# A change to a kernel

A Trainium2 kernel in Tile for eight cores. Each change is traced through the code before it is run; then its result is given, and at the end why.

## The inputs

From the reference program:

~~~python
D_MODEL = 1024
BATCH = 1
SEQ = 2048
DEPTH = 2
DEC_BATCH = 1
DEC_SEQ = 256
PAST_LEN = 128
N_MIXERS = 2
N_ATTN_LAYERS = (DEPTH + 1) // 2
N_FNET_LAYERS = DEPTH // 2
DA_HEADS = 8
DA_HEAD_DIM = D_MODEL // DA_HEADS // 2
DA_V_DIM = 2 * DA_HEAD_DIM
FN_GROUPS = 8
FN_GROUP_DIM = D_MODEL // FN_GROUPS
Q_BLOCK = 128
EPS = 1e-6
SUBLN_EPS = 1e-5
LAMBDA_STD = 0.1
kernel_name = "diffattn_fnet_interleaved_encoder"
_drawn_inputs = setup_float32
def setup_float32(seed: int = 0) -> dict:
    key = jax.random.key(0)
    ks = jax.random.split(key, 16)
    D = D_MODEL
    na, nf = N_ATTN_LAYERS, N_FNET_LAYERS
    nrm = jax.random.normal
    return {
        "x_prompt": nrm(ks[0], (BATCH, SEQ, D), jnp.float32),
        "x_sample": nrm(ks[1], (DEC_BATCH, DEC_SEQ, D), jnp.float32),
        "attn_norm": 1.0 + 0.01 * nrm(ks[2], (na, D), jnp.float32),
        "attn_w_in": nrm(ks[3], (na, D, 4 * D), jnp.float32) * D ** -0.5,
        "attn_lambda_q1": LAMBDA_STD * nrm(ks[4], (na, DA_HEAD_DIM), jnp.float32),
        "attn_lambda_k1": LAMBDA_STD * nrm(ks[5], (na, DA_HEAD_DIM), jnp.float32),
        "attn_lambda_q2": LAMBDA_STD * nrm(ks[6], (na, DA_HEAD_DIM), jnp.float32),
        "attn_lambda_k2": LAMBDA_STD * nrm(ks[7], (na, DA_HEAD_DIM), jnp.float32),
        "attn_subln": 1.0 + 0.01 * nrm(ks[8], (na, DA_V_DIM), jnp.float32),
        "attn_w_out": nrm(ks[9], (na, D, D), jnp.float32) * D ** -0.5,
        "fnet_norm": 1.0 + 0.01 * nrm(ks[10], (nf, D), jnp.float32),
        "fnet_w_in": nrm(ks[11], (nf, D, 2 * D), jnp.float32) * D ** -0.5,
        "fnet_w_out": nrm(ks[12], (nf, D, D), jnp.float32) * D ** -0.5,
        "final_norm": 1.0 + 0.01 * nrm(ks[13], (D,), jnp.float32),
    }
def setup_float32(seed=0):
    import zlib
    import numpy as np
    out = dict(_drawn_inputs(seed))
    spreads = {}
    factors = {'attn_norm': 5.878,
     'attn_lambda_k1': 3.78,
     'attn_lambda_q2': 3.988,
     'attn_subln': 8.0,
     'fnet_norm': 8.0,
     'final_norm': 5.483}
    for name, (base, spread) in spreads.items():
        noise = np.random.default_rng([zlib.crc32(name.encode()), seed]).standard_normal(out[name].shape)
        drawn = base * np.exp(spread * noise) if base else spread * noise
        out[name] = __import__('jax').numpy.asarray(drawn.astype(out[name].dtype))
    for name, factor in factors.items():
        out[name] = (out[name] * factor).astype(out[name].dtype)
    return out
def setup_inputs():
    return {k: jnp.asarray(v).astype(jnp.bfloat16) for k, v in setup_float32(0).items()}
~~~

## The kernel

This version passes the check below.

~~~python
import numpy as np
import concourse.bass as bass
from concourse import mybir
from concourse.libnrt import PhysicalAddress
from concourse.replica_groups import logical_to_physical_core_id, get_dma_mask_from_physical
F32, F16, BF = mybir.dt.float32, mybir.dt.float16, mybir.dt.bfloat16
ALU = mybir.AluOpType
AF = mybir.ActivationFunctionType
GROUPS = [list(range(8))]
S = 2048
SS = 256
T = S + SS
D = 1024
KT = 8
OWN = 288
def input_shard_spec():
    return {}
def _tables():
    k2 = np.arange(128)
    ang = 2 * np.pi * np.outer(k2, k2) / 128
    cs = np.concatenate([np.cos(ang), np.sin(ang)], 1) / 16.0
    csn = np.stack([cs, -cs], 1)
    s = np.arange(1024)
    m = np.arange(512)
    ae = 2 * np.pi * (np.outer(s, 2 * m) % 2048) / 2048
    ao = 2 * np.pi * (np.outer(s, 2 * m + 1) % 2048) / 2048
    df = np.stack([np.cos(ae), np.sin(ae), np.cos(ao), np.sin(ao)], 1) / 64.0
    df = df.reshape(8, 128, 4, 512).transpose(1, 0, 2, 3)
    ny = ((-1.0) ** np.arange(128) / 64.0).reshape(128, 1)
    s2 = np.arange(256)
    a2 = 2 * np.pi * (np.outer(s2, s2) % 256) / 256
    sc = 8.0 / np.sqrt(256.0 * 128.0)
    ds = np.stack([np.cos(a2), -np.sin(a2)], 1) * sc
    ds = ds.reshape(2, 128, 2, 256).transpose(1, 0, 2, 3)
    slopes = np.repeat((8.0 * 2.0 ** -(np.arange(8) + 1.0))[:, None], 128, 1)[:, :, None]
    f16 = lambda a: np.ascontiguousarray(a).astype(np.float16)
    return dict(csn=f16(csn), df=f16(df), ny=f16(ny), ds=f16(ds),
                slopes=np.ascontiguousarray(slopes).astype(np.float32),
                idh=np.eye(128, dtype=np.float16),
                m32=np.ascontiguousarray((np.arange(128)[:, None] % 32 == np.arange(128)[None, :] % 32) / 1024.0).astype(np.float32))
def kernel(tc, ins, outs):
    nc = tc.nc
    ENG = mybir.EngineType
    with tc.manual_schedule(engines={ENG.PE, ENG.DVE, ENG.Activation, ENG.SP, ENG.Pool}):
        _body(tc, ins, outs)
def _body(tc, ins, outs):
    nc = tc.nc
    from contextlib import ExitStack
    ENG = mybir.EngineType
    tb = {k: nc.inline_tensor(v, name="tab_" + k) for k, v in _tables().items()}
    PSUM = bass.MemoryType.PSUM
    xp, xs = ins["x_prompt"], ins["x_sample"]
    w_in = ins["attn_w_in"]
    pid_a = nc.scalar.partition_id()
    pid_g = nc.gpsimd.partition_id()
    def after(dma, inst, reason):
        tc.add_manual_dep(dma.ins, inst.ins.name, mybir.DependencyInfo(mybir.DependencyClass.Sync, mybir.DependencyReason.DATA), reason=reason)
    def opened(outs_, sems):
        x = tc.collective(replica_groups=GROUPS, shared_outs=outs_, sems=sems)
        return x, x.__enter__()
    def a2a(cc, k, dst, src):
        inc = cc.remote_dma_broadcast_einops(dst[:], src[:], remote_sem=cc.sems[k], rearrange="R P S F -> S P R F")
        cc.wait_inc(cc.sems[k], inc, acquire=[dst[:]])
    with ExitStack() as es, nc.allow_non_contiguous_dma(reason="small loads"):
        per = es.enter_context(tc.sbuf_pool(name="per", bufs=1))
        att = es.enter_context(tc.sbuf_pool(name="att", bufs=1))
        ones_bf = per.tile([128, 128], BF, name="ones_bf")
        nc.vector.memset(ones_bf[:], 1.0)
        ones_f = per.tile([128, 128], F32, name="ones_f")
        nc.vector.memset(ones_f[:], 1.0)
        nhalf = per.tile([128, 18], F32, name="nhalf")
        nc.vector.memset(nhalf[:], -0.5)
        epsx = per.tile([128, 1], F32, name="epsx")
        nc.vector.memset(epsx[:], 1e-6)
        idh = per.tile([128, 128], F16, name="idh")
        idb = per.tile([128, 128], BF, name="idb")
        qT = att.tile([128, T], F16, name="qT")
        kT = att.tile([128, T], F16, name="kT")
        V = att.tile([128, 18, 129], F16, name="V")
        zg = att.tile([128, 18, 128], F16, name="zg")
        bias = att.tile([128, 3968], F16, name="bias")
        xown = per.tile([128, KT, OWN], BF, name="xown")
        slope = per.tile([128, 1], F32, name="slope")
        neglam = per.tile([128, 1], F32, name="neglam")
        gsub = per.tile([128, 1], F32, name="gsub")
        gf = per.tile([128, KT], F32, name="gf")
        gab = per.tile([128, KT], BF, name="gab")
        gfb = per.tile([128, KT], BF, name="gfb")
        gsb = per.tile([128, 1], BF, name="gsb")
        lamv = per.tile([128, 4, 64], BF, name="lamv")
        rc = per.tile([128, 18], F32, name="rc")
        rch = per.tile([128, 18], F32, name="rch")
        rsS = per.tile([128, SS], F32, name="rsS")
        send1 = per.tile([128, 8, OWN], F16, name="send1")
        xw = es.enter_context(tc.sbuf_pool(name="xw", bufs=1))
        xT = xw.tile([128, KT, T], BF, name="xT")
        wg = xw.tile([128, KT, 4, 128], F16, name="wg")
        late = es.enter_context(tc.sbuf_pool(name="late", bufs=1, reuse_waits="tile"))
        wo = late.tile([128, KT, D], BF, name="wo")
        wo_src = ins["attn_w_out"][0].rearrange("(t p) c -> p t c", p=128)
        wi_src = ins["fnet_w_in"][0].rearrange("(t p) c -> p t c", p=128)
        with tc.tile_pool(name="aps", bufs=1, space=PSUM) as ap, tc.sbuf_pool(name="atw", bufs=1, reuse_waits="tile") as aw:
            big = lambda: ap.tile([128, 1024], F32, name="sp", bufs=3)
            bank = lambda shape=(128, 512), dt=F32: ap.tile(list(shape), dt, name="ob", bufs=2)
            rs = aw.tile([128, S], F32, name="rs")
            def load_w(eng, pid, j):
                wb = aw.tile([128, KT, 128], BF, name="wb%d" % j, tag="ost", bufs=2)
                eng.dma_start(out=wb[:], in_=w_in[0, :, bass.ds(pid * 128 + j * 1024, 128)].rearrange("(t p) c -> p t c", p=128))
                return wb
            wbs = {}
            nc.gpsimd.dma_start(out=slope[:], in_=tb["slopes"][bass.ds(pid_g, 1), :, :].rearrange("a p o -> (a p) o"))
            nc.scalar.dma_start(out=gab[:], in_=ins["attn_norm"][0].rearrange("(t p) -> p t", p=128))
            for j in (1, 0):
                wbs[j] = load_w(nc.scalar, pid_a, j)
            nc.scalar.preload_act_table_set("natural_log_exp_and_others")
            for o, n in ((0, 256), (256, 256), (512, 512), (1024, 512), (1536, 512)):
                nc.sync.dma_start(out=xT[:, :, o:o + n], in_=xp[0, o:o + n, :], transpose=True)
            pid_s = nc.sync.partition_id()
            nc.sync.dma_start(out=xT[:, :, 2048:2304], in_=xs[0], transpose=True)
            wbs[3] = load_w(nc.sync, pid_s, 3)
            for i, nm in enumerate(("attn_lambda_q1", "attn_lambda_k1", "attn_lambda_q2", "attn_lambda_k2")):
                nc.sync.dma_start(out=lamv[:, i, :], in_=ins[nm][0:1, :].to_broadcast([128, 64]))
            nc.sync.dma_start(out=gsb[:], in_=ins["attn_subln"].rearrange("o p -> p o"))
            nc.sync.dma_start(out=idh[:], in_=tb["idh"][:])
            nc.sync.dma_start(out=gfb[:], in_=ins["fnet_norm"][0].rearrange("(t p) -> p t", p=128))
            bm = aw.tile([128, 2, 128], F16, name="bm", tag="y", bufs=2)
            nc.gpsimd.iota(bm[:, 0], pattern=[[-1, 128]], base=0, channel_multiplier=1, allow_small_or_imprecise_dtypes=True)
            nc.gpsimd.iota(bm[:, 1], pattern=[[1, 128]], base=0, channel_multiplier=-1, allow_small_or_imprecise_dtypes=True)
            nc.gpsimd.iota(bias[:, 0:1920], pattern=[[-1, 1920]], base=1920, channel_multiplier=1, allow_small_or_imprecise_dtypes=True)
            nc.gpsimd.iota(bias[:, 2048:3968], pattern=[[1, 1920]], base=128, channel_multiplier=-1, allow_small_or_imprecise_dtypes=True)
            nc.vector.tensor_tensor(bias[:, 1920:2048], bm[:, 0], bm[:, 1], op=ALU.max)
            nc.gpsimd.memset(V[:, :, 128:129], 1.0)
            warm = aw.tile([128, 512], BF, name="warm", tag="sqj", bufs=2)
            nc.vector.memset(warm[:], 0.0)
            wp = bank()
            for i in range(9):
                nc.tensor.matmul(wp[:], ones_bf[:], warm[:], start=True, stop=True)
            kq0, k12 = big(), big()
            kp = [kq0[:, 0:512], k12[:, 0:512], k12[:, 512:1024], None]
            qp0 = kq0[:, 512:1024]
            sqs = {}
            sss = {}
            def proj(out, j, o, n, ts=range(KT)):
                for t in ts:
                    nc.tensor.matmul(out, wg[:, t, j, :], xT[:, t, o:o + n], start=t == 0, stop=t == KT - 1)
            def fold_w(eng, j):
                eng.tensor_mul(wg[:, :, j, :], wbs[j][:], gab[:].unsqueeze(2).to_broadcast([128, KT, 128]))
            def squares(ci, o, n, tags=("pt", "pt")):
                if n == 512:
                    lo, hi = [aw.tile([128, 4, 512], BF, name="sq%d" % i, tag=tags[i], bufs=7 if tags[i] == "pt" else 3) for i in range(2)]
                else:
                    sq = aw.tile([128, KT, n], BF, name="sqS", tag="p", bufs=3)
                    lo, hi = sq[:, 0:4, :], sq[:, 4:8, :]
                nc.vector.tensor_mul(lo[:, 0:4, :], xT[:, 0:4, o:o + n], xT[:, 0:4, o:o + n])
                nc.scalar.activation(hi[:, 0:3, :], xT[:, 4:7, o:o + n], AF.Square)
                nc.gpsimd.tensor_mul(hi[:, 3, :], xT[:, 7, o:o + n], xT[:, 7, o:o + n])
                sqs[ci] = (lo, hi)
            def rstd(ci, n, out):
                ss = bank()
                i = 0
                for part in sqs[ci]:
                    for t in range(4):
                        nc.tensor.matmul(ss[:, :n], ones_bf[:], part[:, t, :], start=i == 0, stop=i == 7)
                        i += 1
                def act():
                    nc.scalar.activation(out, ss[:, :n], AF.Ln, scale=1.0 / D, bias=epsx[:, 0:1])
                    nc.scalar.activation(out, out, AF.Exp, scale=-0.5)
                return act
            def columns(src, b0, nb):
                sc = bank((128, 16))
                for b in range(nb):
                    nc.tensor.matmul(sc[:, b:b + 1], src[0:1, 128 * b:128 * b + 128], ones_f[0:1, 0:1], start=True, stop=True)
                nc.vector.tensor_copy(rc[:, b0:b0 + nb], sc[:, :nb])
                nc.gpsimd.tensor_scalar(rch[:, b0:b0 + nb], rc[:, b0:b0 + nb], scalar1=0.5, scalar2=None, op0=ALU.mult)
            def k_out(ci, ps, n=512, r=None):
                o = 512 * ci
                nc.vector.tensor_mul(kT[:, o:o + n], ps, rs[:, o:o + n] if r is None else r)
            def q_out(ci, ps, n=512, r=None):
                o = 512 * ci
                nc.vector.scalar_tensor_tensor(qT[:, o:o + n], ps, -1.0, rs[:, o:o + n] if r is None else r, op0=ALU.mult, op1=ALU.mult)
            rsl = lambda ci: rs[:, 512 * ci:512 * ci + 512]
            fold_w(nc.vector, 1)
            fold_w(nc.gpsimd, 0)
            for h in (0, 256):
                proj(kq0[:, h:h + 256], 1, h, 256)
                proj(kq0[:, 512 + h:768 + h], 0, h, 256)
            squares(0, 0, 512)
            act = rstd(0, 512, rsl(0))
            squares(1, 512, 512)
            act()
            proj(kp[1], 1, 512, 512)
            act = rstd(1, 512, rsl(1))
            k_out(0, kp[0])
            q_out(0, qp0)
            nc.vector.tensor_scalar(bias[:], bias[:], scalar1=slope[:, 0:1], scalar2=None, op0=ALU.mult)
            act()
            squares(2, 1024, 512)
            proj(kp[2], 1, 1024, 512)
            k_out(1, kp[1])
            wbs[2] = load_w(nc.scalar, pid_a, 2)
            def scores(t, c):
                sps = [big(), big()]
                for h in (0, 512):
                    for m in range(2):
                        k0 = c * 1024 + h
                        nc.tensor.matmul(sps[m][:, h:h + 512], qT[64 * m:64 * m + 64, t * 128:t * 128 + 128],
                                         kT[64 * m:64 * m + 64, k0:k0 + 512], start=True, stop=True)
                return sps
            PT, OS, SB, MX, ost = {}, {}, {}, {}, {}
            groups = [[0, 1, 2, 3], [4, 5, 6, 7], [8, 9, 10], [16, 17], [11, 12, 13], [14], [15]]
            group_of = {t: g for g in groups for t in g}
            TAIL = (11, 14, 15)
            def ttr(t, c, m, sp):
                if t not in SB:
                    SB[t] = [aw.tile([128, 2048], F32, name="sb", bufs=4) for _ in range(2)]
                    MX[t] = aw.tile([128, 2, 2], F32, name="mx", bufs=4)
                mx = MX[t]
                bo = 1920 - 128 * t + c * 1024
                nc.vector.tensor_tensor_reduce(
                    out=SB[t][m][:, c * 1024:c * 1024 + 1024], in0=sp[:], in1=bias[:, bo:bo + 1024], scale=0.125,
                    scalar=3e38 if c == 0 else mx[:, m, 0:1], op0=ALU.add, op1=ALU.min, accum_out=mx[:, m, c:c + 1])
            def softmax(t, m, split=1):
                p = aw.tile([128, 2048], F16, name="p", bufs=3)
                pt = aw.tile([128, 16, 128], F16, name="pt", bufs=7)
                n = 2048 // split
                for i in range(split):
                    nc.scalar.activation(p[:, n * i:n * i + n], SB[t][m][:, n * i:n * i + n], AF.Exp, scale=-1.0, bias=MX[t][:, m, 1:2])
                    nc.sync.dma_start_transpose(out=pt[:, 16 // split * i:16 // split * (i + 1), :], in_=p[:, n * i:n * i + n])
                PT[t, m] = pt
            events = {}
            def later(n, f):
                events.setdefault(half[0] + n, []).append(f)
            half = [0]
            pend = []
            def evac(f):
                if False:
                    pend.append(f)
                else:
                    f()
            def vz_units(kind, blks):
                hold = {}
                nb, b0 = len(blks), blks[0]
                j = 2 if kind == "v" else 3
                def unit(i):
                    if i == 0:
                        hold["ps"] = bank((128, 2, 128))
                    b = blks[i]
                    for t in range(KT):
                        nc.tensor.matmul(hold["ps"][:, i, :], xT[:, t, b * 128:b * 128 + 128], wg[:, t, j, :], start=t == 0, stop=t == KT - 1)
                    if i == nb - 1:
                        evac(drain)
                def drain():
                    ps = hold["ps"]
                    if kind == "v":
                        for k in range(nb):
                            nc.scalar.activation(V[:, b0 + k, 0:128], ps[:, k], AF.Copy, scale=rc[:, b0 + k:b0 + k + 1])
                        return
                    raw = aw.tile([128, 2, 128], F32, name="raw", bufs=4)
                    nc.scalar.copy(raw[:, :nb], ps[:, :nb])
                    sc = rc[:, b0:b0 + nb].unsqueeze(2).to_broadcast([128, nb, 128])
                    th = aw.tile([128, 2, 128], F16, name="th", bufs=3)
                    for k in range(nb):
                        nc.scalar.activation(th[:, k], ps[:, k], AF.Tanh, scale=rch[:, b0 + k:b0 + k + 1])
                    def rest():
                        nc.gpsimd.tensor_mul(raw[:, :nb], raw[:, :nb], sc)
                        nc.gpsimd.tensor_mul(th[:, :nb], th[:, :nb], raw[:, :nb])
                        nc.gpsimd.tensor_add(zg[:, b0:b0 + nb], th[:, :nb], raw[:, :nb])
                    later(1, rest)
                return lambda: [unit(i) for i in range(nb)]
            def q_units(ci):
                def unit(h):
                    ps = bank((128, 256))
                    o = 512 * ci + 256 * h
                    proj(ps[:], 0, o, 256)
                    evac(lambda: nc.vector.scalar_tensor_tensor(qT[:, o:o + 256], ps[:], -1.0, rs[:, o:o + 256], op0=ALU.mult, op1=ALU.mult))
                return [lambda: unit(0), lambda: unit(1)]
            def sample_kq_units():
                def u2():
                    ps = bank((128, 256))
                    proj(ps[:], 1, 2048, 256)
                    evac(lambda: k_out(4, ps[:], 256, rsS[:]))
                def u3():
                    ps = bank((128, 256))
                    proj(ps[:], 0, 2048, 256)
                    evac(lambda: q_out(4, ps[:], 256, rsS[:]))
                return [u2, u3]
            def pv_units(t):
                def mk(m, k0):
                    def f():
                        if m == 0 and k0 == 0:
                            OS[t] = bank((128, 2, 129))
                        for kb in range(k0, k0 + 8):
                            nc.tensor.matmul(OS[t][:, m, :], PT[t, m][:, kb, :], V[:, kb, :], start=kb == 0, stop=kb == 15)
                        if m == 1 and k0 == 8:
                            pv_done(t)
                    return f
                return [mk(m, k0) for m in range(2) for k0 in (0, 8)]
            def pv_done(t):
                g = group_of[t]
                if t in (14, 15):
                    group_done(g, OS[t][:].unsqueeze(1))
                    return
                def drain():
                    if t == g[0]:
                        ost[g[0]] = aw.tile([128, 4, 2, 129], F32, name="ost", bufs=2)
                    nc.scalar.copy(ost[g[0]][:, t - g[0]], OS[t][:])
                    if t == g[-1]:
                        group_done(g, ost[g[0]])
                evac(drain)
            def group_done(g, O):
                n = len(g)
                hold = {}
                zb = zg[:, g[0]:g[0] + n]
                def c1():
                    r = aw.tile([128, 4, 2], F32, name="r", bufs=2)
                    nc.vector.reciprocal(r[:, :n], O[:, :n, :, 128])
                    nc.vector.tensor_scalar(r[:, :n, 1], r[:, :n, 1], scalar1=neglam[:, 0:1], scalar2=None, op0=ALU.mult)
                    dd = aw.tile([128, 4, 128], F32, name="dd", bufs=2)
                    if g[0] in TAIL:
                        for i in range(n):
                            nc.vector.tensor_scalar(dd[:, i], O[:, i, 0, 0:128], scalar1=r[:, i, 0:1], scalar2=None, op0=ALU.mult)
                        for i in range(n):
                            nc.vector.scalar_tensor_tensor(dd[:, i], O[:, i, 1, 0:128], r[:, i, 1:2], dd[:, i], op0=ALU.mult, op1=ALU.add)
                    else:
                        pr = aw.tile([128, 4, 2, 128], F32, name="pr", bufs=1)
                        nc.gpsimd.tensor_mul(pr[:, :n], O[:, :n, :, 0:128], r[:, :n].unsqueeze(3).to_broadcast([128, n, 2, 128]))
                        nc.gpsimd.tensor_add(dd[:, :n], pr[:, :n, 0], pr[:, :n, 1])
                        nc.gpsimd.tensor_mul(pr[:, :n, 0], dd[:, :n], dd[:, :n])
                        hold["pr"] = pr
                    hold["dd"] = dd
                def c2():
                    dd = hold["dd"]
                    st = aw.tile([128, 4], F32, name="st", bufs=2)
                    rr = aw.tile([128, 4], F32, name="rr", bufs=2)
                    y = aw.tile([128, 4, 128], F16, name="y", bufs=2)
                    hold["y"] = y
                    if g[0] in TAIL:
                        sqj = aw.tile([128, 128], F32, name="sqj", bufs=2)
                        for i in range(n):
                            nc.vector.tensor_tensor_reduce(out=sqj[:], in0=dd[:, i], in1=dd[:, i], scale=1.0 / 128, scalar=1e-5,
                                                           op0=ALU.mult, op1=ALU.add, accum_out=st[:, i:i + 1])
                    else:
                        nc.vector.tensor_reduce(st[:, :n], hold["pr"][:, :n, 0], axis=mybir.AxisListType.X, op=ALU.add)
                        nc.vector.tensor_scalar(st[:, :n], st[:, :n], scalar1=1.0 / 128, scalar2=1e-5, op0=ALU.mult, op1=ALU.add)
                    nc.gpsimd.tensor_tensor(rr[:, :n], st[:, :n], nhalf[:, :n], op=ALU.pow)
                    if g[0] in TAIL:
                        for i in range(n):
                            nc.vector.scalar_tensor_tensor(y[:, i], dd[:, i], rr[:, i:i + 1], zb[:, i], op0=ALU.mult, op1=ALU.mult)
                    else:
                        nc.gpsimd.tensor_mul(dd[:, :n], dd[:, :n], rr[:, :n].unsqueeze(2).to_broadcast([128, n, 128]))
                        nc.gpsimd.tensor_mul(y[:, :n], dd[:, :n], zb)
                def c3():
                    yp = bank((128, 4, 128), F16)
                    for i in range(n):
                        nc.tensor.transpose(yp[:, i], hold["y"][:, i], idh[:])
                    def drain():
                        if g[0] >= 16:
                            nc.scalar.activation(send1[:, :, 256:288], yp[:, 0:2].rearrange("p a (b c) -> p (a b) c", c=32), AF.Copy, scale=gsub[:, 0:1])
                        else:
                            half_, r0 = (0, g[0]) if g[0] < 8 else (128, g[0] - 8)
                            nc.scalar.activation(send1[:, r0:r0 + n, half_:half_ + 128], yp[:, :n], AF.Copy, scale=gsub[:, 0:1])
                    evac(drain)
                if g[0] in TAIL:
                    later(1, lambda: (c1(), c2()))
                    later(2, c3)
                else:
                    later(1, c1)
                    later(4, c2)
                    later(8, c3)
            def sample_scores():
                SB[16] = aw.tile([128, 2, 2, 256], F32, name="sbS", tag="sb", bufs=4)
                MX[16] = aw.tile([128, 2, 2], F32, name="mx", bufs=4)
                for t in (16, 17):
                    sp = big()
                    for m in range(2):
                        nc.tensor.matmul(sp[:, 512 * m:512 * m + 256], qT[64 * m:64 * m + 64, t * 128:t * 128 + 128],
                                         kT[64 * m:64 * m + 64, 2048:2304], start=True, stop=True)
                    for m in range(2):
                        bo = 1920 - 128 * (t - 16)
                        nc.vector.tensor_tensor_reduce(
                            out=SB[16][:, t - 16, m], in0=sp[:, 512 * m:512 * m + 256], in1=bias[:, bo:bo + 256], scale=0.125,
                            scalar=3e38, op0=ALU.add, op1=ALU.min, accum_out=MX[16][:, t - 16, m:m + 1])
            def sample_softmax():
                p = aw.tile([128, 2, 2, 256], F16, name="pS", tag="p", bufs=3)
                pt = aw.tile([128, 8, 128], F16, name="ptS", tag="pt", bufs=7)
                for t in range(2):
                    for m in range(2):
                        nc.scalar.activation(p[:, t, m], SB[16][:, t, m], AF.Exp, scale=-1.0, bias=MX[16][:, t, m:m + 1])
                nc.sync.dma_start_transpose(out=pt[:], in_=p[:].rearrange("p a b c -> p (a b c)"))
                PT[16] = pt
            def sample_pv_units():
                def mk(t):
                    def f():
                        OS[t] = bank((128, 2, 129))
                        for m in range(2):
                            for kb in range(2):
                                nc.tensor.matmul(OS[t][:, m, :], PT[16][:, 4 * (t - 16) + 2 * m + kb, :], V[:, 16 + kb, :], start=kb == 0, stop=kb == 1)
                        pv_done(t)
                    return f
                return [mk(16), mk(17)]
            vu = [vz_units("v", [b, b + 1]) for b in range(0, 18, 2)]
            zu = [vz_units("z", [b, b + 1]) for b in range(0, 18, 2)]
            others = vu[:8] + q_units(1) + zu[0:2] + q_units(2) + vu[8:] + sample_kq_units() + zu[2:4] + q_units(3) + zu[4:6] + zu[8:9] + zu[6:8]
            pvq = []
            def run(q, k):
                for _ in range(min(k, len(q))):
                    q.pop(0)()
            def lambdas():
                lj = aw.tile([128, 64], F32, name="lj", tag="sqj", bufs=2)
                ls = aw.tile([128, 2], F32, name="ls")
                for i in range(2):
                    nc.vector.tensor_tensor_reduce(out=lj[:], in0=lamv[:, 2 * i, :], in1=lamv[:, 2 * i + 1, :], scale=1.0, scalar=0.0,
                                                   op0=ALU.mult, op1=ALU.add, accum_out=ls[:, i:i + 1])
                nc.scalar.activation(ls[:], ls[:], AF.Exp)
                nc.vector.tensor_tensor(neglam[:], ls[:, 1:2], ls[:, 0:1], op=ALU.subtract)
                nc.vector.tensor_scalar(neglam[:], neglam[:], scalar1=-0.2, scalar2=None, op0=ALU.add)
            def pair(t, c):
                sps = scores(t, c)
                return lambda: [ttr(t, c, m, sps[m]) for m in range(2)]
            pair(0, 0)()
            squares(3, 1536, 512, ("pt", "p"))
            act = rstd(2, 512, rsl(2))
            act()
            kp[3] = bank()[:]
            proj(kp[3], 1, 1536, 512)
            k_out(2, kp[2])
            tt = pair(1, 0)
            act = rstd(3, 512, rsl(3))
            act()
            tt()
            columns(rs[:, 0:1536], 0, 12)
            fold_w(nc.vector, 2)
            k_out(3, kp[3])
            run(others, 1)
            columns(rs[:, 1536:2048], 12, 4)
            fold_w(nc.gpsimd, 3)
            nc.gpsimd.tensor_copy(idb[:], idh[:])
            nc.gpsimd.tensor_copy(gf[:], gfb[:])
            nc.gpsimd.tensor_scalar(gsub[:], gsb[:], scalar1=0.4, scalar2=None, op0=ALU.mult)
            half[0] = 2
            order = [(0, 0), (1, 0), (0, 1), (1, 1)] + [(t, s) for t in range(2, 16) for s in range(2)]
            wsteps = [(wo, wo_src, i, slice(0, D)) for i in range(KT)]
            for t in range(1, 16):
                for s in range(2):
                    h = half[0]
                    tt = pair(*order[h])
                    for f in events.pop(h, ()):
                        f()
                    tt()
                    if h == 2:
                        squares(4, 2048, 256)
                    if h == 3:
                        act = rstd(4, 256, rsS[:])
                        act()
                    if h == 4:
                        columns(rsS, 16, 2)
                    if t > 0:
                        softmax(t - 1, s)
                    late_, pend[:] = pend[:], []
                    for f in late_:
                        f()
                    if h == 21:
                        sample_softmax()
                    if h == 3:
                        lambdas()
                    if h == 19:
                        sample_scores()
                    if h == 16:
                        nc.gpsimd.tensor_copy(xown[:, :, 0:128], xT[:, :, bass.ds(pid_g * 128, 128)])
                        nc.gpsimd.tensor_copy(xown[:, :, 128:256], xT[:, :, bass.ds(pid_g * 128 + 1024, 128)])
                        nc.gpsimd.tensor_copy(xown[:, :, 256:288], xT[:, :, bass.ds(pid_g * 32 + 2048, 32)])
                    if s and t >= 2 and wsteps:
                        tl, src, i, cols = wsteps.pop(0)
                        nc.sync.dma_start(out=tl[:, i, cols], in_=src[:, i, cols])
                    if h == 29:
                        assert not others
                        wi = xw.tile([128, KT, 2 * D], BF, name="wi", tag="xT")
                    if h in (29, 30):
                        i = 2 * (h - 29)
                        nc.sync.dma_start(out=wi[:, i:i + 2, 0:D], in_=wi_src[:, i:i + 2, 0:D])
                    if t >= 3 and s == 0:
                        run(pv_units(t - 3), 4)
                    else:
                        run(others, {2: 2, 3: 3, 4: 3, 5: 3}.get(h, 2 if t in (5, 8, 10) else 1))
                    if h == 23:
                        run(sample_pv_units(), 2)
                    half[0] += 1
            for f in pend:
                f()
            half[0] = 32
            softmax(15, 0, 2)
            softmax(15, 1, 2)
            for i in (4, 6):
                nc.sync.dma_start(out=wi[:, i:i + 2, 0:D], in_=wi_src[:, i:i + 2, 0:D])
            for t, ms in ((13, (0, 1)), (14, (0, 1)), (15, (0, 1))):
                for m in ms:
                    for f in events.pop(half[0], ()):
                        f()
                    run(pv_units(t)[2 * m:2 * m + 2], 2)
                    half[0] += 1
            recv1 = att.tile([128, 8, OWN], F16, name="recv1", tag="V")
            x1, c1 = opened([recv1[:]], 1)
            while events:
                for f in events.pop(half[0], ()):
                    f()
                half[0] += 1
            a2a(c1, 0, recv1, send1)
            x1.__exit__(None, None, None)
        _post(tc, ins, outs, es, locals())
def _post(tc, ins, outs, es, env):
    nc = tc.nc
    ENG = mybir.EngineType
    PSUM = bass.MemoryType.PSUM
    names = ("tb", "att", "xw", "late", "wo", "wi", "wi_src", "recv1", "xown", "gf", "ones_bf", "epsx", "nhalf", "idb", "after", "opened", "a2a")
    (tb, att, xw, late, wo, wi, wi_src, recv1, xown, gf, ones_bf, epsx, nhalf, idb, after, opened, a2a) = [env[k] for k in names]
    post = es.enter_context(tc.sbuf_pool(name="post", bufs=1, reuse_waits="tile"))
    dft = post.tile([128, 8, 4, 512], F16, name="dft")
    wf = post.tile([128, KT, D], BF, name="wf")
    csn = post.tile([128, 2, 256], F16, name="csn")
    ny = post.tile([128, 1], F16, name="ny")
    dsm = post.tile([128, 2, 2, 256], F16, name="dsm")
    m32 = post.tile([128, 128], F32, name="m32")
    x2 = post.tile([128, KT, OWN], F32, name="x2")
    x2p = post.tile([128, KT, OWN], BF, name="x2p")
    xg = xw.tile([128, KT, OWN], BF, name="xg", tag="wg")
    send2 = att.tile([128, 8, OWN], F16, name="send2", tag="qT")
    recv2 = att.tile([128, 8, OWN], F16, name="recv2", tag="kT")
    sz = att.tile([128, 8, OWN], F16, name="sz", tag="zg")
    pp = es.enter_context(tc.tile_pool(name="pps", bufs=1, space=PSUM))
    b1 = lambda shape=(128, 512): pp.tile(list(shape), F32, name="b1", bufs=4)
    b2 = lambda: pp.tile([128, 512], F32, name="b2", bufs=4)
    def parity(dst, src):
        return (dst[:, 0:256].rearrange("p (two h i) -> p two h i", two=2, h=2),
                src[:, 0:256].rearrange("p (h i two) -> p two h i", h=2, two=2))
    x2c, c2 = opened([recv2[:]], 1)
    ss = b2()
    for c in range(KT):
        ps = b1()
        for h in range(KT):
            mm = nc.tensor.matmul(ps[:, :OWN], wo[:, h, c * 128:(c + 1) * 128], recv1[:, h, :], start=h == 0, stop=h == KT - 1)
        if c == 0:
            for tl, nm in ((csn, "csn"), (ny, "ny"), (dsm, "ds"), (m32, "m32")):
                after(nc.sync.dma_start(out=tl[:], in_=tb[nm][:]), mm, "after the first exchange")
            nc.sync.dma_start(out=dft[:, :, 0, :], in_=tb["df"][:, :, 0, :])
            nc.sync.dma_start(out=dft[:, :, 1, :], in_=tb["df"][:, :, 1, :])
            for t in range(0, KT, 4):
                nc.sync.dma_start(out=wi[:, t:t + 4, D:2 * D], in_=wi_src[:, t:t + 4, D:2 * D])
            nc.sync.dma_start(out=dft[:, :, 2, :], in_=tb["df"][:, :, 2, :])
            nc.sync.dma_start(out=dft[:, :, 3, :], in_=tb["df"][:, :, 3, :])
        nc.vector.tensor_add(x2[:, c, :], ps[:, :OWN], xown[:, c, :])
        nc.scalar.activation(xg[:, c, :], x2[:, c, :], AF.Copy, scale=gf[:, c:c + 1])
        sq = post.tile([128, OWN], BF, name="sq2", bufs=3)
        nc.scalar.activation(sq[:], x2[:, c, :], AF.Square)
        if c >= 1:
            nc.tensor.matmul(ss[:, :OWN], ones_bf[:], sqp[:], start=c == 1, stop=False)
        sqp = sq
        o, i = parity(x2p[:, c], x2[:, c])
        for two in range(2):
            nc.gpsimd.tensor_copy(o[:, two], i[:, two])
        nc.gpsimd.tensor_copy(x2p[:, c, 256:288], x2[:, c, 256:288])
    lnp = post.tile([128, OWN], F32, name="lnp")
    r2 = post.tile([128, OWN], F32, name="r2")
    nc.scalar.preload_act_table_set("natural_log_exp_and_others")
    def proj(c):
        ps = b1()
        for t in range(KT):
            mm = nc.tensor.matmul(ps[:, :OWN], wi[:, t, c * 128:(c + 1) * 128], xg[:, t, :], start=t == 0, stop=t == KT - 1)
        return ps, mm
    ups = []
    for g in range(8):
        ups.append(proj(g)[0])
        if g == 0:
            nc.tensor.matmul(ss[:, :OWN], ones_bf[:], sqp[:], start=False, stop=True)
            nc.scalar.activation(lnp[:], ss[:, :OWN], AF.Ln, scale=1.0 / D, bias=epsx[:, 0:1])
            nc.scalar.activation(r2[:], lnp[:], AF.Exp, scale=-0.5)
            nc.scalar.preload_act_table_set("exp_and_others")
        nc.vector.tensor_mul(send2[:, g, :], ups[g][:, :OWN], r2[:])
    a2a(c2, 0, recv2, send2)
    x2c.__exit__(None, None, None)
    def zproj(g):
        ps, mm = proj(8 + g)
        zn = post.tile([128, OWN], F16, name="zn", bufs=3)
        nc.vector.tensor_mul(zn[:], ps[:, :OWN], r2[:])
        th = post.tile([128, OWN], F16, name="th", bufs=3)
        nc.scalar.activation(th[:], zn[:], AF.Tanh, scale=0.5)
        o, i = parity(sz[:, g], th)
        _, j = parity(sz[:, g], zn)
        nc.vector.scalar_tensor_tensor(o, i, 1.0, j, op0=ALU.add, op1=ALU.mult)
        nc.vector.scalar_tensor_tensor(sz[:, g, 256:288], th[:, 256:288], 1.0, zn[:, 256:288], op0=ALU.add, op1=ALU.mult)
    for g in range(3):
        zproj(g)
    s3e = post.tile([128, 8, 160], BF, name="s3e")
    s3o = post.tile([128, 8, 128], BF, name="s3o")
    r3e = post.tile([128, 8, 160], BF, name="r3e")
    r3o = post.tile([128, 8, 128], BF, name="r3o")
    XA = post.tile([128, 2, 8, 256], F16, name="XA")
    XS = post.tile([128, 2, 256], F16, name="XS")
    us = post.tile([128, 256], F16, name="us")
    q = post.tile([128, 2, 512], F32, name="q")
    x3c, c3 = opened([r3e[:], r3o[:]], 2)
    nc.gpsimd.tensor_copy(us[:].rearrange("p (r i) -> p r i", r=8), recv2[:, :, 256:288])
    def group_dft(f):
        for R in range(0, 8, 2):
            xa = b1((128, 2, 256))
            for i in range(2):
                mm = nc.tensor.matmul(xa[:, i, :], recv2[:, R + i, 0:128], csn[:, 0, :], start=True, stop=False, skip_group_check=True)
                nc.tensor.matmul(xa[:, i, :], recv2[:, R + i, 128:256], csn[:, f, :], start=False, stop=True, skip_group_check=True)
            if R % 4:
                nc.scalar.copy(XA[:, f, R:R + 2], xa[:])
            else:
                nc.vector.tensor_copy(XA[:, f, R:R + 2], xa[:])
        return mm
    def seq_dft(par, misc):
        Q = b1()
        P = b1()
        for R in range(8):
            nc.tensor.matmul(Q[:], XA[:, par, R, 128:256], dft[:, R, 2 * par + 1, :], start=R == 0, stop=R == 7)
        nc.scalar.copy(q[:, par, :], Q[:])
        for R in range(8):
            nc.tensor.matmul(P[:], XA[:, par, R, 0:128], dft[:, R, 2 * par, :], start=R == 0, stop=R == 7)
        dst = (s3e, s3o)[par]
        qv = q[:, par, :]
        v = lambda a: a.rearrange("p (r i) -> p r i", i=64)
        nc.vector.tensor_sub(dst[:, :, 0:64], v(P[:]), v(qv))
        if par == 0:
            nc.vector.tensor_copy(dst[:, 0, 64:65], misc[:, 256:257])
            nc.vector.tensor_add(dst[:, 0, 65:128], P[:, 511:448:-1], qv[:, 511:448:-1])
            nc.vector.tensor_add(dst[:, 1:8, 64:128], v(P[:, 448:0:-1]), v(qv[:, 448:0:-1]))
        else:
            nc.vector.tensor_add(dst[:, :, 64:128], v(P[:, 511::-1]), v(qv[:, 511::-1]))
    mm = group_dft(0)
    for h in range(2):
        dd = nc.sync.dma_start(out=wf[:, 4 * h:4 * h + 4, :], in_=ins["fnet_w_out"][0].rearrange("(t p) c -> p t c", p=128)[:, 4 * h:4 * h + 4, :])
        after(dd, mm, "after the second exchange")
    xa = b1((128, 2, 256))
    for f in range(2):
        nc.tensor.matmul(xa[:, f, :], us[:, 128 * f:128 * f + 128], csn[:, 0, :], start=True, stop=True, skip_group_check=True)
    nc.scalar.copy(XS[:], xa[:])
    zproj(3)
    misc = b1()
    n = 0
    for t in range(2):
        for j in range(2):
            nc.tensor.matmul(misc[:, 0:256], XS[:, t, 128 * j:128 * j + 128], dsm[:, t, j, :], start=n == 0, stop=n == 3)
            n += 1
    for R in range(8):
        nc.tensor.matmul(misc[:, 256:257], XA[:, 0, R, 0:128], ny[:], start=R == 0, stop=R == 7, skip_group_check=True)
    nc.scalar.copy(s3e[:, :, 128:160], misc[:, 0:256].rearrange("p (r i) -> p r i", r=8))
    seq_dft(0, misc)
    a2a(c3, 0, r3e, s3e)
    for g in range(4, 8):
        zproj(g)
    group_dft(1)
    seq_dft(1, None)
    a2a(c3, 1, r3o, s3o)
    x3c.__exit__(None, None, None)
    gz = att.tile([128, 8, OWN], BF, name="gz", tag="qT")
    Y = att.tile([128, 2, D], BF, name="Y", tag="bias")
    YS = post.tile([128, 256], BF, name="YS")
    wbuf = late.tile([128, 8, D], BF, name="wbuf", tag="wo")
    xbuf = xw.tile([128, 8, D], BF, name="xbuf", tag="xT")
    GS = post.tile([128, 8, 256], BF, name="GS")
    fins = []
    fg = post.tile([128, D], BF, name="fg")
    nc.sync.dma_start(out=fg[:], in_=ins["final_norm"][None, :].to_broadcast([128, D]))
    fgS = post.tile([128, 256], BF, name="fgS")
    for j in range(4):
        nc.sync.dma_start(out=fgS[32 * j:32 * j + 32, :], in_=ins["final_norm"][None, 256 * j:256 * j + 256].to_broadcast([32, 256]))
    def residual(i):
        pair = [b2(), b2()]
        for c in range(KT):
            nc.tensor.matmul(pair[c // 4][:, c % 4 * 128:c % 4 * 128 + 128], x2p[:, c, 128 * i:128 * i + 128], idb[:], start=c % 4 == 0, stop=False, skip_group_check=True)
        fins.append(pair)
    def gate(lo, n, r3, c0):
        for h in range(2):
            nc.vector.tensor_mul(gz[:, 4 * h:4 * h + 4, lo:lo + n], r3[:, 4 * h:4 * h + 4, c0:c0 + n], sz[:, 4 * h:4 * h + 4, lo:lo + n])
    sts = [post.tile([128, 3], F32, name="fst%d" % i) for i in range(3)]
    def final_mm(i):
        ps = fins[i]
        for h in range(2):
            for g in range(8):
                nc.tensor.matmul(ps[h][:], gz[:, g, 128 * i:128 * i + 128], wf[:, g, h * 512:h * 512 + 512],
                                 start=False, stop=g == 7, skip_group_check=True)
            junk = post.tile([128, 512], BF, name="junk", bufs=2)
            nc.scalar.activation(junk[:], ps[h][:], AF.Square, accum_out=sts[i][:, h:h + 1])
    def final_norm(i):
        ps, st = fins[i], sts[i]
        nc.vector.tensor_add(st[:, 0:1], st[:, 0:1], st[:, 1:2])
        nc.vector.tensor_scalar(st[:, 0:1], st[:, 0:1], scalar1=1.0 / D, scalar2=1e-6, op0=ALU.mult, op1=ALU.add)
        nc.gpsimd.tensor_tensor(st[:, 2:3], st[:, 0:1], nhalf[:, 0:1], op=ALU.pow)
        for h in range(2):
            nc.vector.scalar_tensor_tensor(Y[:, i, 512 * h:512 * h + 512], ps[h][:], st[:, 2:3], fg[:, 512 * h:512 * h + 512], op0=ALU.mult, op1=ALU.mult)
    pS = [None]
    def sample_mm():
        ps = b1()
        pS[0] = ps
        for j in range(4):
            for c in range(2):
                nc.tensor.matmul(ps[32 * j:32 * j + 32, 128 * c:128 * c + 128], x2p[:, 2 * j + c, 256:288], idb[:], start=c == 0, stop=False,
                                 skip_group_check=True, tile_position=(0, 32 * j))
        for g in range(8):
            for j in range(4):
                nc.tensor.matmul(ps[32 * j:32 * j + 32, 0:256], gz[:, g, 256:288], wf[:, g, 256 * j:256 * j + 256], start=False, stop=g == 7,
                                 skip_group_check=True, tile_position=(0, 32 * j))
        junk = post.tile([128, 512], BF, name="junk", bufs=2)
        nc.scalar.activation(junk[:, 0:256], ps[:, 0:256], AF.Square, accum_out=sts[2][:, 0:1])
    def sample_norm():
        ps, st = pS[0], sts[2]
        nc.tensor.matmul(ps[:, 384:385], m32[:], st[:, 0:1], start=True, stop=True, skip_group_check=True)
        nc.vector.tensor_scalar(st[:, 1:2], ps[:, 384:385], scalar1=1e-6, scalar2=None, op0=ALU.add)
        nc.gpsimd.tensor_tensor(st[:, 2:3], st[:, 1:2], nhalf[:, 0:1], op=ALU.pow)
        nc.vector.scalar_tensor_tensor(YS[:], ps[:, 0:256], st[:, 2:3], fgS[:], op0=ALU.mult, op1=ALU.mult)
    parts = [(Y[:, 0, :], wbuf), (YS[:], GS), (Y[:, 1, :], xbuf)]
    whole = [wbuf, GS, xbuf]
    x4c, c4 = opened([w[:] for w in whole], 6)
    def send(k):
        src, G = parts[k]
        for arm in tc.SwitchCoreId([ENG.Pool], n=128):
            rank = arm.logical % 8
            node = int(arm) // 128
            phys = lambda r: logical_to_physical_core_id(arm.logical - rank + r, node)
            if rank != 0:
                dst = phys(0)
                pa = PhysicalAddress.from_phys(dst, node_id=node)
                c4.remote_dma(G[:, rank, :], src, remote_sem=c4.sems[2 * k + rank // 4], pid=pa.pnc, routing_id=pa.rid,
                              dma_engine_mask=get_dma_mask_from_physical(arm.pa.phys, dst))
            else:
                if k == 0:
                    c4.wait_entry_barrier(synchronizes=[w[:] for w in whole])
                for i, rs_ in enumerate((range(1, 4), range(4, 8))):
                    c4.wait_inc(c4.sems[2 * k + i], sum(bin(get_dma_mask_from_physical(phys(r), arm.pa.phys)).count("1") for r in rs_), acquire=[G[:, rs_[0]:rs_[-1] + 1, :]])
    residual(0)
    residual(1)
    gate(0, 128, r3e, 0)
    gate(256, 32, r3e, 128)
    final_mm(0)
    sample_mm()
    gate(128, 128, r3o, 0)
    final_norm(0)
    send(0)
    sample_norm()
    send(1)
    final_mm(1)
    final_norm(1)
    send(2)
    x4c.__exit__(None, None, None)
    op = outs[0][0].rearrange("(h r i two) d -> two h i r d", h=2, r=8, two=2)
    osm = outs[1][0].rearrange("(r t) (j c) -> j t r c", r=8, j=4)
    with tc.If(nc.sync.partition_id() == 0):
        for k in range(3):
            src, G = parts[k]
            for r0, r1 in ((0, 1), (1, 4), (4, 8)):
                if k == 1:
                    for j in range(4):
                        v = slice(32 * j, 32 * j + 32)
                        nc.sync.dma_start(out=osm[j, :, r0:r1, :], in_=G[v, r0:r1, :] if r0 else YS[v].unsqueeze(1))
                else:
                    for h in range(2):
                        v = slice(64 * h, 64 * h + 64)
                        nc.sync.dma_start(out=op[k // 2, h, :, r0:r1, :], in_=G[v, r0:r1, :] if r0 else Y[v, k // 2, :].unsqueeze(1))
~~~

## The check

Each version is built for the chip and then run in the instruction-level simulator with its race detector on. The run must end, and the outputs must be finite and agree with the reference within bounds. A version can fail by a data race, a semaphore race, a deadlock, NaN or inf, wrong values, a read of memory that it has not written, or a refusal by the build. The simulator fills memory that was never written with NaN and refuses most reads of bytes that still belong to an earlier tile. Tile gives a tile its slot at its first write; tiles of one tag take their slots in the order in which the code first writes them, while other ready work may be reordered; a deadlock over slots is found when the kernel is built.

## Change 1, to the kernel above

~~~diff
--- before.py
+++ after.py
@@ -116,6 +116,7 @@
             for o, n in ((0, 256), (256, 256), (512, 512), (1024, 512), (1536, 512)):
                 nc.sync.dma_start(out=xT[:, :, o:o + n], in_=xp[0, o:o + n, :], transpose=True)
             pid_s = nc.sync.partition_id()
+            wbs[2] = load_w(nc.sync, pid_s, 2)
             nc.sync.dma_start(out=xT[:, :, 2048:2304], in_=xs[0], transpose=True)
             wbs[3] = load_w(nc.sync, pid_s, 3)
             for i, nm in enumerate(("attn_lambda_q1", "attn_lambda_k1", "attn_lambda_q2", "attn_lambda_k2")):
@@ -154,24 +155,26 @@
                 nc.vector.tensor_mul(lo[:, 0:4, :], xT[:, 0:4, o:o + n], xT[:, 0:4, o:o + n])
                 nc.scalar.activation(hi[:, 0:3, :], xT[:, 4:7, o:o + n], AF.Square)
                 nc.gpsimd.tensor_mul(hi[:, 3, :], xT[:, 7, o:o + n], xT[:, 7, o:o + n])
-                sqs[ci] = (lo, hi)
+                nc.vector.tensor_add(lo[:, 0:4, :], lo[:, 0:4, :], hi[:, 0:4, :])
+                sqs[ci] = lo
+            def rsqrt(out, ps):
+                nc.scalar.activation(out, ps, AF.Ln, scale=1.0 / D, bias=epsx[:, 0:1])
+                nc.scalar.activation(out, out, AF.Exp, scale=-0.5)
             def rstd(ci, n, out):
                 ss = bank()
-                i = 0
-                for part in sqs[ci]:
-                    for t in range(4):
-                        nc.tensor.matmul(ss[:, :n], ones_bf[:], part[:, t, :], start=i == 0, stop=i == 7)
-                        i += 1
-                def act():
-                    nc.scalar.activation(out, ss[:, :n], AF.Ln, scale=1.0 / D, bias=epsx[:, 0:1])
-                    nc.scalar.activation(out, out, AF.Exp, scale=-0.5)
-                return act
-            def columns(src, b0, nb):
+                for t in range(4):
+                    nc.tensor.matmul(ss[:, :n], ones_bf[:], sqs[ci][:, t, :], start=t == 0, stop=t == 3)
+                return lambda: rsqrt(out, ss[:, :n])
+            def columns(b0, nb):
                 sc = bank((128, 16))
                 for b in range(nb):
-                    nc.tensor.matmul(sc[:, b:b + 1], src[0:1, 128 * b:128 * b + 128], ones_f[0:1, 0:1], start=True, stop=True)
-                nc.vector.tensor_copy(rc[:, b0:b0 + nb], sc[:, :nb])
-                nc.gpsimd.tensor_scalar(rch[:, b0:b0 + nb], rc[:, b0:b0 + nb], scalar1=0.5, scalar2=None, op0=ALU.mult)
+                    ci, o = (b0 + b) // 4, 128 * ((b0 + b) % 4)
+                    for t in range(4):
+                        nc.tensor.matmul(sc[:, b:b + 1], sqs[ci][:, t, o:o + 128], ones_bf[:, 0:1], start=t == 0, stop=t == 3)
+                def act():
+                    rsqrt(rc[:, b0:b0 + nb], sc[:, :nb])
+                    nc.gpsimd.tensor_scalar(rch[:, b0:b0 + nb], rc[:, b0:b0 + nb], scalar1=0.5, scalar2=None, op0=ALU.mult)
+                return act
             def k_out(ci, ps, n=512, r=None):
                 o = 512 * ci
                 nc.vector.tensor_mul(kT[:, o:o + n], ps, rs[:, o:o + n] if r is None else r)
@@ -197,7 +200,7 @@
             squares(2, 1024, 512)
             proj(kp[2], 1, 1024, 512)
             k_out(1, kp[1])
-            wbs[2] = load_w(nc.scalar, pid_a, 2)
+            colA = columns(0, 8)
             def scores(t, c):
                 sps = [big(), big()]
                 for h in (0, 512):
@@ -418,6 +421,7 @@
                 sps = scores(t, c)
                 return lambda: [ttr(t, c, m, sps[m]) for m in range(2)]
             pair(0, 0)()
+            colA()
             squares(3, 1536, 512, ("pt", "p"))
             act = rstd(2, 512, rsl(2))
             act()
@@ -428,11 +432,10 @@
             act = rstd(3, 512, rsl(3))
             act()
             tt()
-            columns(rs[:, 0:1536], 0, 12)
             fold_w(nc.vector, 2)
             k_out(3, kp[3])
+            columns(8, 8)()
             run(others, 1)
-            columns(rs[:, 1536:2048], 12, 4)
             fold_w(nc.gpsimd, 3)
             nc.gpsimd.tensor_copy(idb[:], idh[:])
             nc.gpsimd.tensor_copy(gf[:], gfb[:])
@@ -453,7 +456,7 @@
                         act = rstd(4, 256, rsS[:])
                         act()
                     if h == 4:
-                        columns(rsS, 16, 2)
+                        columns(16, 2)()
                     if t > 0:
                         softmax(t - 1, s)
                     late_, pend[:] = pend[:], []
~~~

### Trace

1. Hunks in order.
 - Hunk 1: `wbs[2] = load_w(nc.sync, pid_s, 2)` goes between `pid_s` and the sample transpose; tag `ost`, 2 slots, sync queue.
 - Hunk 2: `squares` adds `hi` into `lo` in place on the vector engine and keeps only `lo`. `rstd` runs 4 matmuls instead of 8. A new `rsqrt` appears. `columns(b0, nb)` contracts `sqs` with `ones_bf` and returns a closure that writes `rc` and `rch`. Tags `pt` (7), `p` (3), `ob` (2).
 - Hunk 3: the scalar-queue load of `wbs[2]` becomes `colA = columns(0, 8)`.
 - Hunk 4: `colA()` follows `pair(0, 0)()`.
 - Hunk 5: the two `columns(rs...)` calls go; `columns(8, 8)()` sits before `run(others, 1)`.
 - Hunk 6: `columns(16, 2)()` at `h == 4`.

2. Tag `ost`. First writes are now wb1, wb0, wb2, wb3, where they were wb1, wb0, wb3, wb2. Can the sync queue hang on wb2? The tile wb2 needs the slot of wb1, released by `fold_w(nc.vector, 1)`. That fold needs `gab` and wb1, both from the scalar queue. Ahead of it on the vector engine are memsets and the max over the two `bm` iotas, none of which needs a sync load. wb3 needs the slot of wb0, released by `fold_w(nc.gpsimd, 0)`, which has only iotas, a memset and the slope load ahead of it. The wait graph has no way back to sync.

3. Do the folds of the new tiles close a loop? `fold_w(nc.vector, 2)` reads wb2, whose load waits on the vector engine's earlier fold 1. `fold_w(nc.gpsimd, 3)` reads wb3, whose load waits on fold 0, earlier on the same engine. The `xs` transpose is now behind wb2, but its readers come no earlier than `squares(4, 2048, 256)` at h=2. The later float32 `ost` tiles start after both folds. `pid_s` is assigned in the line before the new load, and the source slice is the same `pid * 128 + 2048`. Closed.

4. The in-place add. `nc.vector.tensor_add(lo[:, 0:4, :], lo[:, 0:4, :], hi[:, 0:4, :])` reads `hi` planes 0–2 from the scalar `Square` and plane 3 from `nc.gpsimd.tensor_mul(hi[:, 3, :], ...)`; `lo` planes 0–3 come from the vector multiply. Every plane is written before the add, and Tile orders the engines. For n=256, `lo` and `hi` are disjoint halves of `sq`, so input and output coincide exactly or not at all. Both inputs start at partition 0, so the different-quadrant hazard does not arise. It is an elementwise bf16 add, not a reduction.

5. Does the bf16 rounding hurt? Each of 512 pair sums is rounded to 8 significant bits, then summed in fp32 PSUM; the individual errors largely average out over 512 positive terms. The total over four planes still covers all eight feature blocks: planes t and t+4 are paired. The factor `scale=1.0 / D` remains right.

6. The new `columns`. Stationary `sqs[ci][:, t, o:o + 128]` is 128 features by 128 tokens, moving `ones_bf[:, 0:1]` is 128 by 1, and the output is `sc[:, b:b+1]`. The Trainium skill (TensorE) gives `lhsT.T @ rhs`, so partition p of column b holds the sum for token p of that block, the layout `rc` needs. Indices:
 - b0=0: b=0 gives ci 0, o 0; b=5 gives ci 1, o 128; b=7 gives ci 1, o 384.
 - b0=8: b=0 gives ci 2, o 0; b=7 gives ci 3, o 384.
 - b0=16: b=0,1 give ci 4, o 0 and 128, inside width 256.
 All four `t` accumulate with start at 0 and stop at 3.

7. Do eight groups in one bank destroy each other? Each group's four matmuls finish issuing before the next start. The skill's PSUM page says a first matmul clears bits across the bank but not data, and that matmuls complete in program order. Group b is never accumulated into again after the bits clear, so its data stays until `rsqrt` reads it. Sound.

8. `rsqrt(rc[:, b0:b0 + nb], sc[:, :nb])` reads PSUM on ScalarE, which is legal, then writes fp32 SBUF; Exp runs in place with `scale=-0.5`. The value is (mean+eps)^-0.5, as `rs` holds. `rch` is then half of `rc` on gpsimd, SBUF to SBUF. `epsx` was set by an early memset.

9. The `ob` banks, taking alternate slots A and B: wp A, ss0 B, ss1 A, the `colA` sc B, ss2 A, kp3 B, ss3 A, the second sc B, first V bank A. Does the delayed closure hold B too long? sc takes B after `act()` of chunk 0. `colA()` is traced after `pair(0, 0)()`, whose scores use `sp` banks, not `ob`. ss2 needs A, freed by chunk 1's `act()`. kp3 needs B, and `colA()` precedes it. The second sc needs a slot: chunk 3's `act()` frees the one of ss3, and `k_out(3, kp[3])`, which precedes `columns(8, 8)()`, frees the one of kp3. No later allocation waits on an accessor behind itself.

10. Does a longer life of `sqs` exhaust `pt`? Chunks 0, 1, 2 take two tiles each and chunk 3 takes one: exactly 7 slots. The eighth `pt` is from `softmax(0, 0)` at h=2. By then `colA`, `columns(8, 8)` and all rstd matmuls have been traced, and the `hi` tiles end at the adds. A slot can be free without any later instruction.

11. Tag `p`: chunk 3's hi is first, `sqS` at h=2 second, `softmax(0,0)` third. `softmax(0,1)` at h=3 reuses the first, released by the chunk 3 add. `softmax(1,0)` at h=4 may reuse `sqS`; is its last reader earlier? At h=4 `columns(16, 2)()` stands above `softmax(t - 1, s)`, so the reader is traced first. That closes a narrow margin.

12. First readers of `rc`. The first unit, `run(others, 1)`, uses blocks 0 and 1, filled by `colA()`. Consumption of `others` is 1, then 3 after h=2, 6 after h=3, 9 after h=4. Entries 0–7 are V blocks 0–15, filled by `colA()` and `columns(8, 8)()`. The block 16 unit is entry 14, and columns 16–17 are written at h=4. `zu` starts at entry 10, at h=5, after `rch` has its halves. No unwritten column is read.

13. Leftovers. `rsS` is still written by `rstd(4, ...)` for the sample k and q. `ones_f` now has a memset and no reader, which is harmless to values. Nothing else calls `columns` with the old arguments. Every `rstd` caller still receives a callable. No collective or remote semaphore is touched.

14. Weighing. The riskiest new access is the deferred read of `sqs[ci]` by `columns`, since those tiles share slots with the softmax tiles; the h=4 order of `columns(16, 2)()` before `softmax` and the placement of `columns(8, 8)()` before the loop close it. Slots, banks, indices and layout all hold, and the remaining doubt is numerical bounds or an unseen builder rule. The forecast is a pass.

Verdict before the run: it passes the check (chance of passing: 88 in 100).

### Result

The version passed the check.

## Why change 1 passed

A near version deadlocked:

~~~text
concourse.bass_interp.DeadlockException: Deadlock detected!
Tile ob_356 (needed by I-357, InstMatmult from kernel.py::166) is waiting for a slot of tag 'ob' (without tag= or offset=, a tile's tag is its name) of pool 'aps' (bufs=2); all of that tag's slots are held by ob_283, ob_340.
If the tiles on a line above must be live at the same time, raise bufs= for their tag or give some of them another tag.
Core 0, ins I-358, InstMatmult from kernel.py::166 deadlocked waiting for instruction I-357, InstMatmult from kernel.py::166 to start in instruction I-358
[cut]
~~~

From that version to this one:

~~~diff
--- before.py
+++ after.py
@@ -422,4 +422,5 @@
                 return lambda: [ttr(t, c, m, sps[m]) for m in range(2)]
             pair(0, 0)()
+            colA()
             squares(3, 1536, 512, ("pt", "p"))
             act = rstd(2, 512, rsl(2))
@@ -433,9 +434,7 @@
             tt()
             fold_w(nc.vector, 2)
-            colA()
-            colB = columns(8, 8)
+            k_out(3, kp[3])
+            columns(8, 8)()
             run(others, 1)
-            colB()
-            k_out(3, kp[3])
             fold_w(nc.gpsimd, 3)
             nc.gpsimd.tensor_copy(idb[:], idh[:])
~~~

The easiest place to break was tag `ob`, with two slots, now that `columns` returns a closure holding its bank until `act()` reads `sc`. `colA = columns(0, 8)` takes a bank before chunk 2's `rstd`. Here `colA()` runs right after `pair(0, 0)()`, so that bank is released before `kp[3] = bank()[:]` and `rstd(3, 512, rsl(3))` need theirs.

In the near version `colA()` stood below `tt()` and `fold_w(nc.vector, 2)`. ss2 could reuse a slot and its `act()` freed it, but kp3 took that slot while the first `sc` kept the other. The chunk 3 `ss` then found both held, and both releases, `colA()` and `k_out(3, kp[3])`, came later in the code and could not run first: `k_out(3, kp[3])` reads `rsl(3)`, which chunk 3's `act()` writes from that `ss`, and `colA()` follows that `act()` on ScalarE. The message says so: `ob_356` waits while `ob_283` and `ob_340` hold all slots. It gives the tiles only by number. Line 166 is the matmul in `rstd`, and counting tiles and instructions back in code order from `ob_356`, the chunk 3 `ss`, makes `ob_340` kp3 and `ob_283` the first `sc`.

Calling the closure of `columns(8, 8)` at once may shorten a second wait: with `colB` unread and kp3 undrained, the V bank in `run(others, 1)` would have had to wait for `k_out(3, kp[3])`, which came later in the code but needs nothing from that bank, so whether this alone would deadlock is not shown (not run; the first cycle stopped the build).

The deciding rule: a bank is reusable only after its last accessor, and where all of a tag's slots are held, the last accessor of at least one holder must be able to run before the waiting tile.

On a chip. No chip run of this version is shown, and a pass in the simulator leaves that open.

The trace in hindsight. The forecast was right. Step 9 decided it: it listed the banks, saw that "`colA()` precedes" kp3 and that `k_out(3, kp[3])` precedes `columns(8, 8)()`, which are the lines the near version differs in. Its strict alternation of slots A and B is not how slots are given: in the near version kp3 took the slot that ss2 had freed, not the turn of the first `sc`; the forecast does not turn on this.

Step 10 is false in "all rstd matmuls have been traced": `rstd(4, 256, rsS[:])` is traced at h=3, after `softmax(0, 0)` at h=2. It reads `sqS` of tag `p`, so the count of 7 `pt` tiles, 2+2+2+1, stands.

The other recounts hold, including `others` totals 3, 6 and 9 after h=2, 3 and 4. Step 5's averaging was a guess; the result settles that the rounding stays within the check's bounds on these inputs, and that the builder accepts the new instructions.

To carry over. When a change makes a PSUM bank's drain a closure called later, list that tag's banks in code order and check that each closure runs before the allocation that needs its slot.
